# A change to a kernel

A Trainium2 kernel in raw Bass. Each change is traced through the code before it is run; then its result is given, and at the end why.

## The inputs

From the reference program:

~~~python
D_MODEL = 1024
BATCH = 1
SEQ = 256
DEPTH = 1
N_META = 16
CONV_WIDTH = 3
D_CONV = D_MODEL
CONV_GROUPS = 16
SB_HEAD_DIM = 64
SB_HEADS = 16
D_ATTN = SB_HEADS * SB_HEAD_DIM
N_BRANCH = 2
D_IN = 3 * D_CONV + 3 * D_ATTN + N_BRANCH * D_MODEL
D_FF = 2816
Q_BLOCK = 128
RMS_EPS = 1e-6
DEPTH_2 = 2
SSD_WIDTH = D_MODEL
SSD_HEAD_DIM = 64
SSD_HEADS = SSD_WIDTH // SSD_HEAD_DIM
SSD_GROUPS = 2
SSD_HEADS_PER_GROUP = SSD_HEADS // SSD_GROUPS
SSD_STATE = 64
SSD_CONV = 4
SSD_CHUNK = 128
SSD_CONV_DIM = SSD_WIDTH + 2 * SSD_GROUPS * SSD_STATE
GLA_HEADS = 8
GLA_VALUE_WIDTH = D_MODEL
GLA_KEY_WIDTH = D_MODEL // 2
GLA_HEAD_K = GLA_KEY_WIDTH // GLA_HEADS
GLA_HEAD_V = GLA_VALUE_WIDTH // GLA_HEADS
GLA_GATE_RANK = 16
GLA_GATE_NORMALIZER = 16.0
GLA_CHUNK = 64
EVEN_SPLITS = (SSD_WIDTH, SSD_CONV_DIM, SSD_HEADS, GLA_KEY_WIDTH, GLA_KEY_WIDTH, GLA_VALUE_WIDTH, GLA_GATE_RANK, GLA_VALUE_WIDTH)
EVEN_IN_WIDTH = sum(EVEN_SPLITS)
MOBA_HEADS = 16
MOBA_HEAD_DIM = 64
def setup_inputs(seed=0):
    out = dict(first_inputs(seed))
    for name, value in second_inputs(seed + 1).items():
        if name != "x":
            out[name + "_2"] = value
    return out
def setup_inputs(seed=0):
    import zlib
    import numpy as np
    out = dict(_drawn_inputs(seed))
    spreads = {}
    factors = {'b_gate': 7.532,
     'even_norm_2': 3.858,
     'even_conv_b_2': 6.131,
     'even_ssd_norm_2': 7.505,
     'even_gate_b_2': 5.795,
     'even_gla_norm_2': 8.0,
     'odd_norm_2': 8.0,
     'final_norm_2': 20.306,
     'even_d_skip_2': 22.345}
    for name, (base, spread) in spreads.items():
        noise = np.random.default_rng([zlib.crc32(name.encode()), seed]).standard_normal(out[name].shape)
        drawn = base * np.exp(spread * noise) if base else spread * noise
        out[name] = jnp.asarray(drawn.astype(out[name].dtype))
    for name, factor in factors.items():
        out[name] = (out[name] * factor).astype(out[name].dtype)
    return out
~~~

## The kernel

This version passes the check below. Parts that the changes do not touch are left out, as marked.

~~~python
from contextlib import ExitStack
import numpy as np
import concourse.bass as bass
from concourse import mybir
F32 = mybir.dt.float32
F32R = mybir.dt.float32r
I32 = mybir.dt.int32
ALU = mybir.AluOpType
ACT = mybir.ActivationFunctionType
AX_X = mybir.AxisListType.X
P = 128
D = 1024
KT = D // P
META = 16
L = 256
T = META + L
TA = META - 2
# ... lines 18 to 24 left out
LR_ROW = 32
SEG = ((0, 0, TA), (NA, 128, 128), (NA + T - 128, 256, 256))
ZC = NA + (T - 128) + (T - 256)
CC = 256 + 128
# ... lines 29 to 88 left out
BPC = 8
CW = BPC * P
STREAM = tiles_of_stream()
# ... lines 92 to 111 left out
RING = 4
OTHER_BANKS = {("fu", 2): (4,), ("fg", 2): (5,), ("ex", 1): (5,)}
BANK_OF, EARLIER = [], []
for _s, _i, _blocks, _n in STREAM:
# ... lines 116 to 120 left out
def build(nc, xT, params, weights, masks, gate_w2, out, scratch):
    with ExitStack() as ctx:
        def sb(name, cols, dt=F32):
            return ctx.enter_context(nc.sbuf_tensor(name, [P, cols], dt))
        sems = {}
        def S(name):
            if name not in sems:
                sems[name] = ctx.enter_context(nc.semaphore(name))
            return sems[name]
        raw = sb("raw_weights", RAW * CW)
        whi = sb("weights_hi", RING * CW, F32R)
        wlo = sb("weights_lo", RING * CW, F32R)
        xhi_t = sb("x_hi", KT * T, F32R)
        xlo_t = sb("x_lo", KT * T, F32R)
        YW = 3 * KT * NA
        yhi_t = sb("y_hi", YW, F32R)
        ylo_t = sb("y_lo", YW, F32R)
        h_t = sb("hidden", KT * T)
        prm = sb("params", NPARAM)
        msk = sb("masks", MASK_COLS)
        gw2 = sb("gate_w2", 512)
# ... lines 142 to 147 stand in the diff
        ps = ctx.enter_context(nc.psum_tensor("ps", [P, 8, 512], F32))
        def v3(ap, n):
            return ap.rearrange("p (a b) -> p a b", a=n)
        xhi, xlo, H = v3(xhi_t[:], KT), v3(xlo_t[:], KT), v3(h_t[:], KT)
        yhi = yhi_t[:].rearrange("p (s a b) -> p s a b", s=3, a=KT)
        ylo = ylo_t[:].rearrange("p (s a b) -> p s a b", s=3, a=KT)
        fhi, flo = v3(yhi_t[:, 0:FT * L], FT), v3(ylo_t[:, 0:FT * L], FT)
# ... lines 155 to 160 left out
        def mask(name):
            o, n = MASKS[name]
            return msk[:, o:o + n]
# ... lines 164 to 166 left out
        class Area:
            def __init__(self, at=0):
                self.at = at
            def __call__(self, *shape):
                n = int(np.prod(shape))
                ap = arena[:, self.at:self.at + n]
                self.at += n
                assert self.at <= ARENA, self.at
# ... lines 175 to 205 left out
        xs = A5(KT, L)
        gcs = A5(4, L)
        cb = A5(2, CC)
        tkc = v3(scans[:], 2)
        e_q = A5(2, L)
        e_k = A5(2, L)
        vb = A5(2, 2, L)
        th = A5(2, L)
        zs = A5(2, L)
        gs = A5(4, L)
# ... lines 216 to 222 left out
        qe = A10(2, 2, L)
        qg = A10(2, 2, L)
# ... lines 225 to 232 left out
        ka = A10(2, L)
        kb = A10(2, L)
        eg = A10(2, L)
        em = A10(L)
# ... lines 237 to 239 left out
        gtmp = xs[:, 4:8, :]
# ... lines 241 to 266 left out
            def sig(self, ins, name, k=1):
                ins.then_inc(S(name), k)
                self.n[name] = self.n.get(name, 0) + k
                self.last = (name, self.n[name])
                return ins
            def step(self, ins):
                return self.sig(ins, self.own)
            def settle(self):
                if self.last:
                    self.eng.wait_ge(S(self.last[0]), self.last[1])
        def need(eng, name, n):
            if n > 0:
                eng.wait_ge(S(name), n)
        freed = {}
        parts = 0
        for s_, i_, b_, n_ in STREAM:
            f = FIRST_BLOCK[s_, i_]
            for j in range(len(b_)):
                if (f + j) % BPC == BPC - 1:
                    if j == len(b_) - 1:
                        freed[(f + j) // BPC] = ("out_ready", FIRST_OUT[s_, i_] + n_)
                    elif n_ > 1:
# ... lines 289 to 299 left out
        for s_, i_, b_, n_ in STREAM:
            name = {"v": "v_scaled", "gc": "gate_raw", "ga": "gate_raw", "pc": "conv_merged", "pa": "att_merged", "wo": "mout_ready",
                    "fd": "mout_ready", "fu": "u_ready", "fg": "ffn_y", "es": "small_ready", "ez": "z_half",
                    "eg": "z_half", "ev": "v_taken", "eb": "conv_in",
                    "ec": "conv_in", "ex": "conv_in", "eo1": "eo1_taken", "eo2": "h_ready", "mo": "h_ready", "mz": "mz_half"}.get(s_, "out_taken")
            for o in range(n_):
                if name == "h_ready" and s_ == "eo2" and i_ == 0:
# ... lines 307 to 313 stand in the diff
        @block.sync
        def _(sp_):
            half = CW // 2
            cuts = (0, 2 * T, 4 * T, KT * T)
            def load_x(n):
                sp_.dma_start(h_t[:, cuts[n]:cuts[n + 1]], xT[:, cuts[n]:cuts[n + 1]]).then_inc(S(f"load_x{n}"), 16)
# ... lines 320 to 340 left out
        def _(pool):
            g = Steps(pool, "pool_step")
# ... lines 343 to 358 left out
            def ffn_low(i):
                pool.wait_ge(S("ffn_hi"), i + 1)
                g.settle()
                g.sig(nc.gpsimd.tensor_tensor(flo[:, i, :], fy[:, i % 2, :], fhi[:, i, :].bitcast(F32),
                                              ALU.subtract), "ffn_split")
# ... lines 364 to 372 left out
            for buf in (cT, scr2[:, :, 0:3], scans[:], qe, qg, sc):
                g.sig(nc.gpsimd.memset(buf, 0.0), "zeroed")
            add_squares(3 * KT, META)
            def ssd_weights(u):
                for h in (2 * u, 2 * u + 1):
                    pool.wait_ge(S("decay_exp"), h + 1)
                    g.settle()
                    g.sig(nc.gpsimd.tensor_tensor(dec[:, h % 4, :], dec[:, h % 4, :], cb[:, h // 8, :], ALU.mult),
                          "m_ready")
            def ssd_add(u):
                pool.wait_ge(S("sqy_ready"), u + 1)
                g.settle()
                g.sig(nc.gpsimd.tensor_tensor(sqacc, sqacc, sqy[:, u % 2, :], ALU.add), "sum_part")
            def gla_keys(p):
                k = p % 2
                pool.wait_ge(S("gla_exp"), p + 1)
                pool.wait_ge(S("out_taken"), K_TAKEN[p])
                need(pool, "gla_o", p - 1)
                g.settle()
# ... lines 392 to 400 stand in the diff
                    g.step(nc.gpsimd.tensor_tensor(qg[rows, k, e, :], eg[rows, k, :], e_q[rows, k, :], ALU.mult))
# ... lines 402 to 435 stand in the diff
        @block.scalar
        def _(act):
            a = Steps(act, "act_step")
            A = nc.scalar.activation
            def exp_and_ln():
                nc.scalar.preload_act_table_set("natural_log_exp_and_others")
# ... lines 442 to 455 left out
            def feed(tile):
                for _ in chunk_of(tile):
                    split_hi()
            def x_high_of(kt, gain, t0, base):
                act.wait_ge(S("h_ready"), base + kt + 1)
                a.sig(A(xhi[:, kt, t0:T], H[:, kt, t0:T], ACT.Copy, scale=pcol(gain, kt)), "x_hi")
# ... lines 462 to 650 left out
            def tap(tile, ct, dst):
                n = CONVS.index(tile)
                act.wait_ge(S("conv_in"), n + 1)
                a.sig(A(dst, scr2[:, n % 2, 0:L], ACT.Identity, scale=pcol("even_conv", ct),
                        bias=pcol("even_conv_b", ct)), "conv_tap")
# ... lines 656 to 668 left out
            def half_tanh(tile, src):
                if tile in CONVS:
                    act.wait_ge(S("xconv"), CONVS.index(tile) + 1)
                else:
                    act.wait_ge(S("z_half"), taken[FIRST_OUT[tile]][1])
                a.sig(A(th[:, HALF[tile] % 2, :], src, ACT.Tanh), "z_tanh")
# ... lines 675 to 707 left out
            feed(("ev", 0))
            half_tanh(("ex", 0), xs[:, 0, :])
            def decays(u):
                act.wait_ge(S("spread"), 16 * (u + 1))
                need(act, "y_ready", u - 1)
                for h in (2 * u, 2 * u + 1):
                    for t in range(2):
                        w_ = slice(0, L) if t == 0 else slice(L, CC)
                        a.step(A(dec[:, h % 4, w_], bc[:, h % 2, P * t:L], ACT.Relu,
                                 bias=tkc[:, t, LR_ROW + h:LR_ROW + h + 1], scale=-1.0))
                done = a.n["act_step"]
                for n, h in enumerate((2 * u, 2 * u + 1)):
                    act.wait_ge(S("act_step"), done - 2 + 2 * n)
                    a.sig(A(dec[:, h % 4, :], dec[:, h % 4, :], ACT.Exp, scale=-1.0), "decay_exp")
                if u + 1 < KT:
                    spread(u + 1)
            def take_values(p):
                need(act, "gla_o", p - 1)
                for o in range(2):
                    n = FIRST_OUT["ev", p] + o
                    act.wait_ge(S("out_ready"), n + 1)
                    a.sig(A(vb[:, p % 2, o, :], bank(BANK_OF[n])[:, 0:L], ACT.Copy, scale=rcol[:, o:o + 1]), "v_taken")
            def take_keys(p):
                act.wait_ge(S("klT_ready"), p + 1)
                need(act, "kv_ready", p - 1)
                a.sig(A(klt[:, p % 2].rearrange("p a b -> p (a b)"), bank(6)[:, 0:L], ACT.Copy), "klt_ready")
            def ssd_high(u):
                act.wait_ge(S("yz_ready"), u + 1)
                need(act, "sum_part", u - 2)
                a.sig(A(ehi[:, u, :], xs[:, u, :], ACT.Copy, scale=pcol("ssd_norm", u)), "ye_hi")
# ... lines 738 to 750 stand in the diff
                a.sig(A(osq, bank(6), ACT.Square), "gla_sq")
            def gla_rms(p):
                if p < 3:
                    exp_and_ln()
                act.wait_ge(S("gla_sums"), p + 1)
                need(act, "gla_og", 2 * p)
                a.settle()
                a.step(A(orv, bank(4), ACT.Ln, scale=1.0 / P, bias=epsb))
                a.settle()
                a.sig(A(orv, orv, ACT.Exp, scale=-0.5), "gla_rms")
            def gla_high(p):
                for h in (2 * p, 2 * p + 1):
# ... lines 763 to 811 stand in the diff
                ssd_high(u + 1)
                if p < 3:
                    tap(("ex", u + 3), u + 3, xs[:, u + 3, :])
                    feed(("eq", p + 1))
                    half_tanh(("ex", u + 3), xs[:, u + 3, :])
            exp_and_ln()
            gla_squares(3)
# ... lines 819 to 821 left out
            gla_rms(3)
            feed(("eo1", 2))
            gla_high(3)
# ... lines 825 to 836 left out
            def soft_exp(j):
                for h in (2 * j, 2 * j + 1):
                    act.wait_ge(S("m_max"), h + 1)
                    q, s_ = h % 4, mst[:, h % 4, :]
                    a.step(A(pr[:, q, 0:P], pr[:, q, 0:P], ACT.Exp, scale=-1.0, bias=s_[:, 0:1],
# ... lines 842 to 869 left out
            for i in range(KT - 1):
# ... lines 871 to 873 left out
                a.sig(A(fin[:, :, i, :], H[:, i, META:T].rearrange("p (c t) -> p c t", c=2), ACT.Copy,
                        scale=pcol("final_norm", i)), "gained")
            feed(("mo", KT - 1))
            for c in range(2):
                w_ = slice(META + P * c, META + P * c + P)
                act.wait_ge(S("h_ready"), 3 * KT + KT + c)
                a.sig(A(sq[:, KT - 1, w_], H[:, KT - 1, w_], ACT.Square), "sq_ready")
            for c in range(2):
                w_ = slice(META + P * c, META + P * c + P)
# ... lines 883 to 890 left out
        def _(dve):
            d = Steps(dve, "dve_step")
            V = nc.vector
            nxt = [0]
            TT, STT, TS = V.tensor_tensor, V.scalar_tensor_tensor, V.tensor_scalar
            def split_lo():
                c = nxt[0]
                nxt[0] += 1
                if c >= NCHUNKS:
                    return
                dve.wait_ge(S("hi_ready"), c + 1)
                s = c % RING
                d.sig(TT(wlo[:, s * CW:(s + 1) * CW], raw[:, (c % RAW) * CW:(c % RAW + 1) * CW],
                         whi[:, s * CW:(s + 1) * CW].bitcast(F32), ALU.subtract), "lo_ready")
            def feed(tile):
                for _ in chunk_of(tile):
                    split_lo()
# ... lines 908 to 920 left out
            def half_low(c, n):
                dve.wait_ge(S("hi_ready" if n else "hi_half"), c + 1)
                w_ = slice(c * CW + n * half, c * CW + n * half + half)
# ... lines 924 to 1074 left out
            def post_norm(nth, gain_post, gain_pre, base, t0):
# ... lines 1076 to 1086 left out
                def add(kt):
# ... lines 1088 to 1158 left out
            feed(("eb", 0))
# ... lines 1160 to 1163 left out
            def conv_in(tile):
                r = result(tile, 0, L)
                d.settle()
                d.sig(TT(scr2[:, CONVS.index(tile) % 2, 3:3 + L], r, rL, ALU.mult), "conv_in")
            def conv_rest(tile, ct, dst):
                n = CONVS.index(tile)
                dve.wait_ge(S("conv_tap"), n + 1)
                for j in (1, 2, 3):
                    d.settle()
                    ins = STT(out=dst, in0=scr2[:, n % 2, j:L + j], scalar=pcol("even_conv", 10 * j + ct), in1=dst,
                              op0=ALU.mult, op1=ALU.add)
                    d.sig(ins, "xconv") if j == 3 else d.step(ins)
            def z_full(tile, dst, src=None, name="dve_step", rows=slice(0, P)):
                src = dst if src is None else src
                n = HALF[tile]
                dve.wait_ge(S("z_tanh"), n + 1)
                d.sig(STT(out=dst, in0=th[rows, n % 2, :], scalar=1.0, in1=src, op0=ALU.add, op1=ALU.mult), name)
            def gate_sum():
                dve.wait_ge(S("gate_ln"), 1)
                d.sig(TT(gtmp, gtmp, grel, ALU.add), "gate_sp")
            def ssd_weights(u):
                for h in (2 * u, 2 * u + 1):
                    dve.wait_ge(S("decay_exp"), h + 1)
                    d.sig(TT(dec[:, h % 4, :], dec[:, h % 4, :], cb[:, h // 8, :], ALU.mult), "m_ready")
# ... lines 1188 to 1195 stand in the diff
            d.step(TT(scans[0:16, :], small2[0:16, :], small1[0:16, :], ALU.add))
            d.step(TS(acol[0:16, 1:2], acol[0:16, 0:1], -1.0, None, ALU.mult))
            d.settle()
            d.step(TS(small2[0:16, :], scans[0:16, :], acol[0:16, 1:2], None, ALU.mult))
            d.settle()
            d.sig(V.tensor_tensor_scan(acs[0:16, :], mask("ones")[0:16, 0:L], small2[0:16, :], 0.0, ALU.mult, ALU.add),
                  "acs_ready")
            d.settle()
            d.sig(V.tensor_copy(scans[LR_ROW:LR_ROW + 16, :], acs[0:16, :]), "scans_ready")
            feed(("ec", 0))
            conv_rest(("eb", 0), 8, bT)
            conv_in(("ex", 0))
            feed(("ex", 0))
            conv_rest(("ec", 0), 9, cvo)
            conv_in(("ex", 1))
            feed(("ex", 1))
            def take_queries(p):
                r = result(("eq", p), 0, L)
                need(dve, "gla_qk", p - 1)
                d.sig(STT(out=e_q[:, p % 2, :], in0=r, scalar=0.125, in1=rL, op0=ALU.mult, op1=ALU.mult), "out_taken")
            def take_keys(p):
                r = result(("ek", p), 0, L)
                d.sig(TT(e_k[:, p % 2, :], r, rL, ALU.mult), "out_taken")
            def z_half(tile, dst):
                r = result(tile, 0, L)
                d.settle()
                d.sig(STT(out=dst, in0=r, scalar=0.5, in1=rL, op0=ALU.mult, op1=ALU.mult), "z_half")
            def ssd_args(u):
                dve.wait_ge(S("xT_ready"), u + 1)
                d.settle()
                dtv = tkc[:, :, 2 * u:2 * u + 2].unsqueeze(3).to_broadcast([P, 2, 2, 64])
                d.sig(TT(xd.rearrange("p t (h c) -> p t h c", c=64),
                         bank(5)[:, 0:L].rearrange("p (t h c) -> p t h c", t=2, c=64), dtv, ALU.mult), "xd_ready")
            def ssd_y(u):
                dve.wait_ge(S("y_ready"), u + 1)
                d.sig(STT(out=xs[:, u, :], in0=xs[:, u, :], scalar=pcol("d_skip", u), in1=bank(5)[:, 0:L],
                          op0=ALU.mult, op1=ALU.add), "ssd_y")
            def gate_y(u):
                d.settle()
                d.sig(TT(xs[:, u, :], xs[:, u, :], zs[:, u % 2, :], ALU.mult), "yz_ready")
            def ssd_low(u):
                dve.wait_ge(S("ye_hi"), u + 1)
                d.sig(STT(out=elo[:, u, :], in0=xs[:, u, :], scalar=pcol("ssd_norm", u),
                          in1=ehi[:, u, :].bitcast(F32), op0=ALU.mult, op1=ALU.subtract), "ye_split")
            def gla_scores(p):
                dve.wait_ge(S("sc_ready"), p + 1)
                for t in range(2):
                    ins = V.copy_predicated(sc[:, t, :], mask("chunk").bitcast(I32), bank(6)[:, L * t:L * t + L])
                    d.sig(ins, "sc_taken") if t else d.step(ins)
            def gla_states(p):
                dve.wait_ge(S("kv_ready"), p + 1)
                kv = [bank((6, 4)[n % 2])[:, P * n:P * n + P] for n in range(3)]
                d.step(V.tensor_copy(st[:, 0, :], kv[0]))
                for n in (1, 2):
                    d.settle()
                    ins = STT(out=st[:, n, :], in0=st[:, n - 1, :], scalar=eg[:, p % 2, 64 * n + 63:64 * n + 64],
                              in1=kv[n], op0=ALU.mult, op1=ALU.add)
                    d.sig(ins, "st_ready") if n == 2 else d.step(ins)
            def gla_norm(p):
                dve.wait_ge(S("gla_rms"), p + 1)
                for hh in range(2):
                    w_ = slice(L * hh, L * hh + L)
                    ins = STT(out=orv[:, w_], in0=bank(6)[:, w_], scalar=pcol("gla_norm"), in1=orv[:, w_],
# ... lines 1259 to 1261 left out
                for hh in range(2):
                    g_ = gs[:, (2 * p + hh) % 4, :]
                    d.sig(TT(g_, g_, orv[:, L * hh:L * hh + L], ALU.mult), "gla_og")
            def gla_low(p):
                for h in (2 * p, 2 * p + 1):
                    dve.wait_ge(S("go_hi"), h + 1)
                    d.sig(TT(elo[:, KT + h, :], gs[:, h % 4, :], ehi[:, KT + h, :].bitcast(F32), ALU.subtract),
                          "go_split")
            take_queries(0)
            take_keys(0)
            z_full(("eb", 0), bT, name="xsilu")
            for g_ in range(2):
                r = slice(64 * g_, 64 * g_ + 64)
                z_full(("ec", 0), cT[r, g_, :], cvo[r], "xsilu" if g_ else "dve_step", r)
            feed(("eq", 0))
            feed(("ek", 0))
            conv_rest(("ex", 0), 0, xs[:, 0, :])
            for g_ in range(2):
                dve.wait_ge(S("cb_ready"), g_ + 1)
                d.sig(TT(cb[:, g_, :], bank(4 + g_)[:, 0:CC], mask("causal"), ALU.mult), "cb_taken")
# ... lines 1282 to 1291 stand in the diff
                    take_keys(p)
                    feed(("ek", p))
                    feed(("ev", p))
                    ssd_y(u)
                    z_half(("ez", u), zs[:, 0, :])
# ... lines 1297 to 1330 stand in the diff
                feed(("ez", u + 1))
                ssd_low(u)
                if p < 3:
                    z_full(("ex", u + 2), xs[:, u + 2, :], name="xsilu")
                z_half(("eg", u + 1), gs[:, (u + 1) % 4, :])
                ssd_y(u + 1)
                gla_scores(p)
                feed(("eg", u + 1))
                z_full(("ez", u + 1), zs[:, 1, :])
                gate_y(u + 1)
                z_full(("eg", u + 1), gs[:, (u + 1) % 4, :])
                ssd_low(u + 1)
                if p == 1:
                    decay_sums(1)
                if p < 3:
                    conv_in(("ex", u + 3))
                gla_states(p)
                if p < 3:
                    feed(("ex", u + 3))
                    conv_rest(("ex", u + 3), u + 3, xs[:, u + 3, :])
            def residual(stage, then):
                for i in range(KT):
                    r = result((stage, i), 0, L)
                    d.settle()
                    d.sig(TT(H[:, i, META:T], r, H[:, i, META:T], ALU.add), "h_ready")
# ... lines 1356 to 1394 left out
            def scores_max(j):
                dve.wait_ge(S("s_ready"), j + 1)
                for h in (2 * j, 2 * j + 1):
                    s_, t_ = pr[:, h % 4, :], mst[:, h % 4, :]
                    b_ = bank(4 + 2 * (j % 2) + h % 2)
                    for t in range(2):
                        w_ = slice(0, P) if t == 0 else slice(P, CC)
                        ins = V.tensor_tensor_reduce(out=s_[:, w_], in0=b_[:, w_], in1=mask("causal_neg")[:, w_],
                                                     scale=-1.0, scalar=3.0e38, op0=ALU.add, op1=ALU.min,
                                                     accum_out=t_[:, t:t + 1])
                        d.sig(ins, "m_max") if t else d.step(ins)
            def normalise(j):
# ... lines 1407 to 1411 left out
                for h in (2 * j, 2 * j + 1):
                    s_, t_ = pr[:, h % 4, :], mst[:, h % 4, :]
                    for t in range(2):
                        w_ = slice(0, P) if t == 0 else slice(P, CC)
# ... lines 1416 to 1468 left out
            for c in range(2):
                w_ = slice(META + P * c, META + P * c + P)
# ... lines 1471 to 1477 left out
        def _(pe):
# ... lines 1479 to 1485 left out
            def project(tile, hi, lo, a, b, ready=None, toks=None):
# ... lines 1487 to 1490 left out
                for j in range(0, nb, step):
                    c, kt = (f + j) // BPC, j // step
                    at = (c % RING) * CW + ((f + j) % BPC) * P
# ... lines 1494 to 1517 left out
            def project_together(tiles, hi, lo, spans, ready_hi, ready_lo, after=None):
                for tile in tiles:
                    bank_free(FIRST_OUT[tile])
                for kt in range(KT):
                    ready_hi(kt)
                    for passes in (((whi, hi), (wlo, hi)), ((whi, lo),)):
                        if len(passes) == 1:
                            ready_lo(kt)
                        for tile, (a, b) in zip(tiles, spans):
# ... lines 1527 to 1529 left out
                            at = (c % RING) * CW + kt * P
# ... lines 1531 to 1543 left out
            def post_sums(nth, base, t0):
# ... lines 1545 to 1549 left out
                for c, (b_, a0, a1) in enumerate(parts):
# ... lines 1551 to 1554 left out
                    mm(b_[:, 0:a1 - a0], ones, sq[:, KT - 1, a0:a1], start=False, stop=True).then_inc(
# ... lines 1556 to 1569 left out
            toksL = [(META, META + P), (META + P, T)]
# ... lines 1571 to 1590 left out
            def scores(p):
                pe.wait_ge(S("out_taken"), Q_TAKEN[p])
                need(pe, "loga_taken", 2 * p)
                for n, (c0, k0, t0) in enumerate(SEG):
                    for e in range(2):
                        rows = slice(64 * e, 64 * e + 64)
# ... lines 1597 to 1599 left out
            def survive(p):
                pe.wait_ge(S("neg_masks"), 2)
                c1, c2 = SEG[1][0], SEG[2][0]
                for n, part in enumerate((f_hi, f_lo)):
                    for e in range(2):
                        pe.wait_ge(S("f_lo" if n else "f_hi"), 2 * p + e + 1)
                        zb, f_ = bank(4 + e), part[:, e, :]
                        at = (4 + e) * 512 + 256 - TA
# ... lines 1608 to 1615 left out
            def attend(p):
                pe.wait_ge(S("a_ready"), 2 * p + 2)
                need(pe, "att_split", p - 1)
                for n, (c0, k0, t0) in enumerate(SEG):
                    for e in range(2):
                        rows = slice(64 * e, 64 * e + 64)
# ... lines 1622 to 1702 left out
            pe.wait_ge(S("xsilu"), 2)
# ... lines 1704 to 1709 left out
            def turn_x(u):
                pe.wait_ge(S("xsilu"), 2 + u + 1)
                need(pe, "ssd_y", u)
                for t in range(2):
                    ins = tr(bank(5)[:, P * t:P * t + P], xs[:, u, P * t:P * t + P], ident)
                ins.then_inc(S("xT_ready"), 1)
            def ssd_heads(u):
                pe.wait_ge(S("xd_ready"), u + 1)
                for h in (2 * u, 2 * u + 1):
                    pe.wait_ge(S("m_ready"), h + 1)
                    rows = slice(64 * (h % 2), 64 * (h % 2) + 64)
                    for t in range(2):
                        ins = mm(bank(5)[rows, P * t:L], xd[:, t, rows], dec[:, h % 4, (0, L)[t]:(L, CC)[t]],
                                 start=t == 0, stop=t == 1, skip_group_check=True)
                ins.then_inc(S("y_ready"), 1)
# ... lines 1725 to 1727 left out
            def turn_keys(p):
                pe.wait_ge(S("gla_kl"), p + 1)
                need(pe, "gla_on", p)
                for t in range(2):
                    ins = tr(bank(6)[:, P * t:P * t + P], kb[:, p % 2, P * t:P * t + P], ident)
                ins.then_inc(S("klT_ready"), 1)
            def gla_scores(p):
                pe.wait_ge(S("gla_qk"), p + 1)
                pe.wait_ge(S("gla_ka"), 1)
                pe.wait_ge(S("klt_ready"), p + 1)
                for t in range(2):
                    ins = mm(bank(6)[:, L * t:L * t + L], ka[:, p % 2, P * t:P * t + P],
                             qe[:, p % 2, :, P * t:P * t + P], start=True, stop=True)
                ins.then_inc(S("sc_ready"), 1)
            def gla_kv(p):
                pe.wait_ge(S("sc_taken"), p + 1)
                pe.wait_ge(S("v_taken"), 2 * p + 2)
                need(pe, "gla_rms", p)
                for n in range(3):
                    rows = slice(64 * (n % 2), 64 * (n % 2) + 64)
                    for e in range(2):
                        ins = mm(bank((6, 4)[n % 2])[64 * e:64 * e + 64, P * n:P * n + P],
                                 klt[rows, p % 2, n // 2, 64 * e:64 * e + 64], vb[rows, p % 2, n // 2, P * e:P * e + P],
                                 start=True, stop=True, skip_group_check=True)
                ins.then_inc(S("kv_ready"), 1)
            def gla_out(p):
# ... lines 1754 to 1759 left out
                for n in (1, 2, 3):
                    ins = mm(ob[:, :, 64 * n:64 * n + 64], st[:, n - 1, :], qg[:, p % 2, :, 64 * n:64 * n + 64],
                             start=False, stop=n == 3, skip_group_check=True)
                ins.then_inc(S("gla_o"), 1)
            def gla_sums(p):
                pe.wait_ge(S("gla_sq"), p + 1)
                mm(bank(4), ones, osq, start=True, stop=True).then_inc(S("gla_sums"), 1)
# ... lines 1767 to 1773 stand in the diff
                    project(("ek", p), xhi, xlo, META, T)
                    gla_out(p - 1)
                    project(("ev", p), xhi, xlo, META, T, toks=toksL)
# ... lines 1777 to 1782 stand in the diff
                if p:
                    turn_keys(p)
                else:
                    pe.wait_ge(S("cb_taken"), 2)
                    turn_x(0)
                if p < 3:
                    project(("ex", u + 2), xhi, xlo, META, T)
                if p == 0:
                    ssd_heads(0)
                project(("ez", u + 1), xhi, xlo, META, T)
                if p:
                    ssd_heads(u + 1)
# ... lines 1795 to 1809 stand in the diff
                if kt == 5:
                    gla_out(3)
            project_together([("eo1", i) for i in range(3)], ehi, elo, [(0, L)] * 3,
                             lambda kt: pe.wait_ge(S("ye_hi"), kt + 1),
                             lambda kt: pe.wait_ge(S("ye_split"), kt + 1), last_scan)
            ssd_sums()
            project(("eo1", 3), ehi, elo, 0, L)
            gla_sums(3)
# ... lines 1818 to 1826 left out
            rinv_by_token(toksL, 7).then_inc(S("rinv_T"), 1)
            for i in range(2):
                project(("mv", i), xhi, xlo, META, T, toks=toksL)
            pe.wait_ge(S("rcol3"), 1)
            MQ = [taken[FIRST_OUT["mq", p]][1] for p in range(KT)]
            def m_scores(j):
                pe.wait_ge(S("out_taken"), MQ[j])
                need(pe, "mo_ready", j - 1)
                for t in range(2):
                    for e in range(2):
                        rows = slice(64 * e, 64 * e + 64)
                        ins = mm(bank(4 + 2 * (j % 2) + e)[:, (0, P)[t]:(P, CC)[t]], mqp[rows, j % 2, P * t:P * t + P],
# ... lines 1839 to 1847 left out
            def m_attend(j):
                pe.wait_ge(S("p_taken"), 2 * j + 2)
                b_ = bank(4 + 2 * (j % 2))
                for t, (c0, c1) in enumerate(((0, L), (L, CC))):
                    for e in range(2):
                        h, rows = 2 * j + e, slice(64 * e, 64 * e + 64)
# ... lines 1854 to 1960 left out
~~~

## The check

Each version is built for the chip and then run in the instruction-level simulator with its race detector on. The run must end, and the outputs must be finite and agree with the reference within bounds. A version can fail by a data race, a semaphore race, a deadlock, NaN or inf, wrong values, a read of memory that it has not written, or a refusal by the build. The simulator fills memory that was never written with NaN and refuses most reads of bytes that still belong to an earlier tile.

## Change 1, to the kernel above

~~~diff
--- before.py
+++ after.py
@@ -142,6 +142,7 @@
         rinv = sb("rinv", T)
         rpost = sb("rinv_post", T)
         rcol = sb("rinv_by_token", 4)
+        decay_cols = sb("decay_columns", 48)[:].rearrange("p (k i c) -> p k i c", k=3, i=4)
         arena = sb("arena", ARENA)
         acol = sb("decay_rate", 2)
         scans = sb("dt_and_cumsum", 256)
@@ -307,7 +308,10 @@
                     cnt[name] = 2 * KT
                 cnt[name] = cnt.get(name, 0) + 1
                 taken[FIRST_OUT[s_, i_] + o] = (name, cnt[name])
-        HALF = {t: n for n, t in enumerate((s_, i_) for s_, i_, b_, n_ in STREAM if s_ in ("eb", "ec", "ex", "ez", "eg"))}
+        FIRST_HALF = [("eb", 0), ("ec", 0), ("ex", 0), ("ex", 1), ("ex", 2), ("ez", 0), ("eg", 0), ("ex", 3), ("ez", 1),
+                      ("eg", 1)]
+        HALF = {t: n for n, t in enumerate(FIRST_HALF + [(s_, i_) for s_, i_, b_, n_ in STREAM
+                                                         if s_ in ("ex", "ez", "eg") and (s_, i_) not in FIRST_HALF])}
         CONVS = [t for t in HALF if t[0] in ("eb", "ec", "ex")]
         K_TAKEN = [taken[FIRST_OUT["ek", p]][1] for p in range(4)]
         STORES = ((0, 0, 2), (0, 2, 5), (0, 5, KT), (1, 0, 4), (1, 4, KT))
@@ -392,9 +396,8 @@
                 g.sig(nc.gpsimd.tensor_tensor(kb[:, k, :], kb[:, k, :], e_k[:, k, :], ALU.mult), "gla_kl")
             def gla_products(p):
                 k = p % 2
-                if p:
-                    g.settle()
-                    g.step(nc.gpsimd.tensor_tensor(ka[:, k, :], ka[:, k, :], e_k[:, k, :], ALU.mult))
+                g.settle()
+                g.step(nc.gpsimd.tensor_tensor(ka[:, k, :], ka[:, k, :], e_k[:, k, :], ALU.mult))
                 for e in range(2):
                     rows = slice(64 * e, 64 * e + 64)
                     g.settle()
@@ -402,34 +405,14 @@
                     g.settle()
                     ins = nc.gpsimd.tensor_tensor(qe[rows, k, e, :], em[rows], e_q[rows, k, :], ALU.mult)
                     g.sig(ins, "gla_qk") if e else g.step(ins)
-            def gla_args(p):
-                pool.wait_ge(S("decay_sum"), 2 * (p // 2) + 2)
-                need(pool, "sc_ready", p - 1)
-                g.settle()
-                k = p % 2
-                gv = gcs[:, p, :].rearrange("p (c t) -> p c t", t=64)
-                g.step(nc.gpsimd.tensor_tensor(ka[:, k, :].rearrange("p (c t) -> p c t", t=64), gv,
-                                               gv[:, :, 32:33].to_broadcast([P, 4, 64]), ALU.subtract))
-                g.sig(nc.gpsimd.tensor_tensor(kb[:, k, :].rearrange("p (c t) -> p c t", t=64),
-                                              gv[:, :, 63:64].to_broadcast([P, 4, 64]), gv, ALU.subtract), "gla_arg")
             pool.wait_ge(S("cb_taken"), 2)
-            for p in range(4):
-                if p:
-                    ssd_weights(2 * p)
-                else:
-                    gla_args(0)
-                if p:
-                    gla_keys(p)
-                else:
-                    pool.wait_ge(S("gla_exp"), 1)
+            for p in range(1, 4):
+                ssd_weights(2 * p)
+                gla_keys(p)
                 gla_products(p)
-                if p:
-                    ssd_add(2 * p - 1)
-                    ssd_weights(2 * p + 1)
-                if p:
-                    ssd_add(2 * p)
-                if p < 3:
-                    gla_args(p + 1)
+                ssd_add(2 * p - 1)
+                ssd_weights(2 * p + 1)
+                ssd_add(2 * p)
             ssd_add(KT - 1)
             add_squares(5 * KT, META)
             add_squares(6 * KT, META)
@@ -738,13 +721,14 @@
                 a.sig(A(sqy[:, u % 2, :] if u else sqacc, xs[:, u, :], ACT.Square), "sqy_ready")
             def gla_exps(p):
                 k = p % 2
-                act.wait_ge(S("gla_arg"), p + 1)
+                act.wait_ge(S("gla_bias"), p // 2 + 1)
                 need(act, "gla_qk", p)
+                need(act, "sc_ready", p - 1)
                 need(act, "st_ready", p - 1)
-                a.step(A(em, ka[:, k, :], ACT.Exp, scale=-1.0 / 16))
-                a.step(A(kb[:, k, :], kb[:, k, :], ACT.Exp, scale=-1.0 / 16))
-                a.settle()
-                a.step(A(ka[:, k, :], ka[:, k, :], ACT.Exp, scale=1.0 / 16))
+                for n, (dst, scale) in enumerate(((kb[:, k, :], 1.0 / 16), (ka[:, k, :], 1.0 / 16), (em, -1.0 / 16))):
+                    for c in range(4):
+                        w_ = slice(64 * c, 64 * c + 64)
+                        a.step(A(dst[:, w_], gcs[:, p, w_], ACT.Exp, scale=scale, bias=decay_cols[:, n, p, c:c + 1]))
                 a.sig(A(eg[:, k, :], gcs[:, p, :], ACT.Exp, scale=-1.0 / 16), "gla_exp")
             def gla_squares(p):
                 act.wait_ge(S("gla_o"), p + 1)
@@ -763,49 +747,68 @@
                     act.wait_ge(S("gla_og"), h + 1)
                     a.sig(A(ehi[:, KT + h, :], gs[:, h % 4, :], ACT.Copy), "go_hi")
             decays(0)
-            for p in range(4):
+            take_values(0)
+            feed(("ez", 0))
+            half_tanh(("ex", 1), xs[:, 1, :])
+            feed(("eg", 0))
+            decays(1)
+            feed(("ex", 2))
+            gla_exps(0)
+            feed(("ez", 1))
+            tap(("ex", 2), 2, xs[:, 2, :])
+            take_keys(0)
+            feed(("eg", 1))
+            half_tanh(("ex", 2), xs[:, 2, :])
+            feed(("ex", 3))
+            half_tanh(("ez", 0), zs[:, 0, :])
+            act.wait_ge(S("xsilu"), 5)
+            half_tanh(("eg", 0), gs[:, 0, :])
+            decays(2)
+            tap(("ex", 3), 3, xs[:, 3, :])
+            feed(("eq", 1))
+            for p in range(1, 4):
                 u = 2 * p
-                if p:
-                    feed(("ek", p))
+                feed(("ek", p))
+                if p == 1:
+                    gla_exps(1)
+                    take_values(1)
+                    feed(("ev", 1))
+                    half_tanh(("ex", 3), xs[:, 3, :])
+                    gla_squares(0)
+                    half_tanh(("ez", 1), zs[:, 1, :])
+                    act.wait_ge(S("xsilu"), 6)
+                    half_tanh(("eg", 1), gs[:, 1, :])
+                    ssd_high(0)
+                    decays(3)
+                    ssd_high(1)
+                    gla_rms(0)
+                    feed(("ez", 2))
+                    half_tanh(("ez", 2), zs[:, 0, :])
+                else:
                     gla_squares(p - 1)
                     gla_exps(p)
                     feed(("ev", p))
-                take_values(p)
-                if p:
+                    take_values(p)
                     gla_rms(p - 1)
-                feed(("ez", u))
-                if p:
+                    feed(("ez", u))
                     half_tanh(("ez", u), zs[:, 0, :])
                     decays(u + 1)
-                    feed(("eg", u))
-                    half_tanh(("eg", u), gs[:, u % 4, :])
-                else:
-                    half_tanh(("ex", 1), xs[:, 1, :])
-                    decays(1)
-                    feed(("eg", 0))
-                    half_tanh(("ez", 0), zs[:, 0, :])
-                    gla_exps(0)
-                    half_tanh(("eg", 0), gs[:, 0, :])
-                if p:
-                    gla_high(p - 1)
-                    take_keys(p)
+                feed(("eg", u))
+                half_tanh(("eg", u), gs[:, u % 4, :])
+                gla_high(p - 1)
+                take_keys(p)
                 if p < 3:
                     feed(("ex", u + 2))
                 ssd_high(u)
                 if p < 3:
                     tap(("ex", u + 2), u + 2, xs[:, u + 2, :])
                 feed(("ez", u + 1))
-                if p == 0:
-                    take_keys(0)
                 if p < 3:
                     half_tanh(("ex", u + 2), xs[:, u + 2, :])
                 half_tanh(("ez", u + 1), zs[:, 1, :])
-                if p == 0:
-                    feed(("eg", 1))
                 if p < 3:
                     decays(u + 2)
-                if p:
-                    feed(("eg", u + 1))
+                feed(("eg", u + 1))
                 half_tanh(("eg", u + 1), gs[:, (u + 1) % 4, :])
                 if p < 3:
                     feed(("ex", u + 3))
@@ -1188,8 +1191,12 @@
             def decay_sums(n):
                 dve.wait_ge(S("gate_sp"), 1)
                 for i in (2 * n, 2 * n + 1):
-                    d.sig(V.tensor_tensor_scan(gcs[:, i, :], mask("restart"), gtmp[:, i, :], 0.0, ALU.mult, ALU.add),
-                          "decay_sum")
+                    d.step(V.tensor_tensor_scan(gcs[:, i, :], mask("restart"), gtmp[:, i, :], 0.0, ALU.mult, ALU.add))
+                d.settle()
+                at = gcs[:, 2 * n:2 * n + 2, :].rearrange("p i (c t) -> p i c t", t=64)
+                for k, (t, scale) in enumerate(((63, -1.0 / 16), (32, -1.0 / 16), (32, 1.0 / 16))):
+                    ins = TS(decay_cols[:, k, 2 * n:2 * n + 2, :], at[:, :, :, t], scale, None, ALU.mult)
+                    d.sig(ins, "gla_bias") if k == 2 else d.step(ins)
             conv_in(("eb", 0))
             conv_in(("ec", 0))
             dve.wait_ge(S("dt_ln"), 1)
@@ -1282,10 +1289,68 @@
             z_full(("ex", 0), xs[:, 0, :], name="xsilu")
             split_lo()
             conv_rest(("ex", 1), 1, xs[:, 1, :])
-            for p in range(4):
+            def first_products():
+                dve.wait_ge(S("gla_exp"), 1)
+                d.sig(TT(kb[:, 0, :], kb[:, 0, :], e_k[:, 0, :], ALU.mult), "gla_kl")
+                d.sig(TT(ka[:, 0, :], ka[:, 0, :], e_k[:, 0, :], ALU.mult), "gla_ka")
+                for e in range(2):
+                    rows = slice(64 * e, 64 * e + 64)
+                    d.step(TT(qg[rows, 0, e, :], eg[rows, 0, :], e_q[rows, 0, :], ALU.mult))
+                    ins = TT(qe[rows, 0, e, :], em[rows], e_q[rows, 0, :], ALU.mult)
+                    d.sig(ins, "gla_qk") if e else d.step(ins)
+            def gate_both(u):
+                z_full(("ez", u), zs[:, u % 2, :])
+                z_full(("eg", u), gs[:, u % 4, :])
+                gate_y(u)
+            dve.wait_ge(S("tkc_ready"), 1)
+            ssd_args(0)
+            ssd_weights(0)
+            split_lo()
+            z_full(("ex", 1), xs[:, 1, :], name="xsilu")
+            z_half(("ez", 0), zs[:, 0, :])
+            feed(("ez", 0))
+            ssd_y(0)
+            gate_sum()
+            decay_sums(0)
+            feed(("eg", 0))
+            z_half(("eg", 0), gs[:, 0, :])
+            ssd_weights(1)
+            ssd_args(1)
+            conv_in(("ex", 2))
+            feed(("ex", 2))
+            first_products()
+            z_half(("ez", 1), zs[:, 1, :])
+            feed(("ez", 1))
+            conv_rest(("ex", 2), 2, xs[:, 2, :])
+            ssd_y(1)
+            z_half(("eg", 1), gs[:, 1, :])
+            gla_scores(0)
+            z_full(("ex", 2), xs[:, 2, :], name="xsilu")
+            feed(("eg", 1))
+            conv_in(("ex", 3))
+            ssd_args(2)
+            gla_states(0)
+            feed(("ex", 3))
+            for p in range(1, 4):
                 u = 2 * p
-                if p:
-                    take_queries(p)
+                take_queries(p)
+                if p == 1:
+                    take_keys(1)
+                    gate_both(0)
+                    feed(("eq", 1))
+                    conv_rest(("ex", 3), 3, xs[:, 3, :])
+                    ssd_y(2)
+                    feed(("ek", 1))
+                    z_full(("ex", 3), xs[:, 3, :], name="xsilu")
+                    gate_both(1)
+                    feed(("ev", 1))
+                    z_half(("ez", 2), zs[:, 0, :])
+                    ssd_args(3)
+                    ssd_low(0)
+                    feed(("ez", 2))
+                    ssd_low(1)
+                    gla_norm(0)
+                else:
                     feed(("eq", p))
                     z_full(("ex", u + 1), xs[:, u + 1, :], name="xsilu")
                     ssd_args(u)
@@ -1297,34 +1362,14 @@
                     gla_norm(p - 1)
                     feed(("ez", u))
                     ssd_args(u + 1)
-                    z_half(("eg", u), gs[:, u % 4, :])
-                else:
-                    dve.wait_ge(S("tkc_ready"), 1)
-                    ssd_args(0)
-                    ssd_weights(0)
-                    split_lo()
-                    z_half(("ez", 0), zs[:, 0, :])
-                    z_full(("ex", 1), xs[:, 1, :], name="xsilu")
-                    gate_sum()
-                    decay_sums(0)
-                    ssd_y(0)
-                    ssd_weights(1)
-                    feed(("ez", 0))
-                    z_half(("eg", 0), gs[:, 0, :])
-                    ssd_args(1)
-                    dve.wait_ge(S("gla_exp"), 1)
-                    d.sig(TT(kb[:, 0, :], kb[:, 0, :], e_k[:, 0, :], ALU.mult), "gla_kl")
+                z_half(("eg", u), gs[:, u % 4, :])
                 feed(("eg", u))
-                if p == 0:
-                    d.sig(TT(ka[:, 0, :], ka[:, 0, :], e_k[:, 0, :], ALU.mult), "gla_ka")
                 z_full(("ez", u), zs[:, 0, :])
                 gate_y(u)
                 z_full(("eg", u), gs[:, u % 4, :])
-                if p:
-                    gla_low(p - 1)
+                gla_low(p - 1)
                 if p < 3:
                     conv_in(("ex", u + 2))
-                if p < 3:
                     feed(("ex", u + 2))
                     conv_rest(("ex", u + 2), u + 2, xs[:, u + 2, :])
                 z_half(("ez", u + 1), zs[:, 1, :])
@@ -1767,7 +1812,16 @@
             pe.wait_ge(S("tkc_ready"), 1)
             for p in range(4):
                 u = 2 * p
-                if p:
+                if p == 1:
+                    project(("eq", 1), xhi, xlo, META, T)
+                    gla_scores(0)
+                    project(("ek", 1), xhi, xlo, META, T)
+                    turn_x(2)
+                    gla_kv(0)
+                    project(("ev", 1), xhi, xlo, META, T, toks=toksL)
+                    ssd_heads(2)
+                    gla_out(0)
+                elif p:
                     project(("eq", p), xhi, xlo, META, T)
                     turn_x(u)
                     gla_kv(p - 1)
@@ -1777,6 +1831,8 @@
                     ssd_heads(u)
                     gla_sums(p - 1)
                 project(("ez", u), xhi, xlo, META, T)
+                if p == 1:
+                    gla_sums(0)
                 if p:
                     turn_x(u + 1)
                 project(("eg", u), xhi, xlo, META, T)
@@ -1795,15 +1851,13 @@
                 else:
                     turn_x(1)
                 project(("eg", u + 1), xhi, xlo, META, T)
-                if p == 0:
-                    turn_keys(0)
-                    ssd_heads(1)
-                else:
+                if p:
                     gla_scores(p)
                 if p < 3:
                     project(("ex", u + 3), xhi, xlo, META, T)
                 if p == 0:
-                    gla_scores(0)
+                    ssd_heads(1)
+                    turn_keys(0)
             def last_scan(kt):
                 if kt == 2:
                     gla_kv(3)
~~~

### Trace

1. Hunks in order.
- New SBUF tensor `decay_cols` [P,3,4,4], 48 fp32 columns.
- `HALF` reordered through `FIRST_HALF`; `CONVS` follows. Touches the `z_tanh` counts and the `th` slots.
- Pool `gla_products`: the `if p` is removed. `gla_args` (waits `decay_sum`, `sc_ready`) is removed. The loop runs p=1..3 and loses the `gla_exp` wait.
- Act `gla_exps`: waits `gla_bias`, `sc_ready`; writes `kb`, `ka`, `em` from `gcs` with a bias column.
- Act schedule: trip 0 unrolled, trip 1 special.
- DVE `decay_sums`: writes `decay_cols`, signals `gla_bias`.
- DVE schedule: `first_products` (takes `qg`/`qe` for p=0 from Pool), `gate_both`, new order.
- PE: `gla_scores(0)`, `turn_x(2)`, `gla_kv(0)`, `ssd_heads(2)`, `gla_out(0)`, `gla_sums(0)`, `ssd_heads(1)`, `turn_keys(0)` move. Banks 4, 5, 6.

2. Values. kb was exp(-(g63-g)/16); now scale 1/16 and bias -g63/16, the same. ka is exp((g-g32)/16) with k=1 bias -g32/16. em is exp(-(g-g32)/16) with k=2 bias +g32/16. `decay_sums(0)` writes columns p=0,1 and `decay_sums(1)` p=2,3; the wait `p // 2 + 1` matches. The `d.settle()` orders the scans before the `TS` reads. A [P,1] fp32 bias is legal. The tensor adds 192 bytes per partition.

3. `HALF` order: eb0=0, ec0=1, ex0=2, ex1=3, ex2=4, ez0=5, eg0=6, ex3=7, ez1=8, eg1=9, then ez2=10, eg2=11. Act issues `half_tanh` as ex1, ex2, ez0, eg0, ex3, ez1, eg1, ez2, eg2, which agrees. DVE `z_full` reads in the same order. `CONVS` stays eb0, ec0, ex0, ex1, ex2, ex3.

4. Does a tanh overwrite a `th` slot (n%2) before DVE read entry n-2?
- ex2 (4): waits `xconv`>=5, after `z_full(ex0)` on DVE.
- ez0 (5): `z_half`>=1 comes after `z_full(ex1)`, which was moved ahead for this.
- eg0 (6): `xsilu`>=5 is ex2's read.
- ex3 (7): `xconv`>=6 comes after `gate_both(0)`, which also covers ez1 (8).
- eg1 (9): `xsilu`>=6 is ex3's read.
- ez2 (10): its `z_half` follows `gate_both(1)`.
Each slot has its closing wait.

5. PE order is now: ez0, eg0, `turn_x(0)`, ex2, `ssd_heads(0)`, ez1, `turn_x(1)`, eg1, ex3, `ssd_heads(1)`, `turn_keys(0)`, eq1, `gla_scores(0)`, ek1, `turn_x(2)`, `gla_kv(0)`, and so on. The diff leaves eg0, `turn_x(0)`, ex2 and ez1 where they were; only the tail of trip 0 and trip 1 move.

6. DVE order from the unrolled block: `ssd_args(0)`, `ssd_weights(0)`, `z_half(ez0)`, `ssd_y(0)`, `decay_sums(0)`, `feed(eg0)`, `z_half(eg0)`, `ssd_weights(1)`, `ssd_args(1)`, `conv_in(ex2)`, `feed(ex2)`, `first_products`, `z_half(ez1)`, `feed(ez1)`, `conv_rest(ex2)`, `ssd_y(1)`, `z_half(eg1)`, `gla_scores(0)`, `z_full(ex2)`, `feed(eg1)`, `conv_in(ex3)`.

7. Can DVE `ssd_args(1)` be met? It waits `xT_ready`>=2, given by PE `turn_x(1)`, which follows `project(ez1)`. Each projection needs its PSUM bank free (`bank_free`). ex2's result is taken by `conv_in(ex2)`, after `ssd_args(1)`. If ez1 used ex2's bank a cycle would form. `OTHER_BANKS` and bank 7, 4–6 usage leave banks for rotation, but the `BANK_OF` rule is left out. In the old order DVE took ex2 after `ssd_args(1)` too, with the same PE order up to `turn_x(1)`, so that edge is unchanged by the diff.

8. Can DVE `gla_scores(0)` be met? It waits `sc_ready`>=1. PE gives that only after projecting eg1, ex3 and eq1. Two dependencies remain.
- Banks: ex3 is taken by `conv_in(ex3)` and eq1 by `take_queries(1)`, both after `gla_scores(0)`. eg1 is taken before. Two outstanding results need two rotating banks; the tiles before them, ez1 and eg1, are already taken. A rotation of two or more suffices.
- Weights: eq1 needs its chunk split (`lo_ready`) before DVE blocks.

9. Count the DVE splits. The ring has `RING = 4` slots and a chunk is `BPC = 8` blocks, one K=1024 tile. `feed(tile)` splits once per chunk of the tile, so it runs ahead of PE by a fixed lead. The slot of chunk c is free once chunk c-4 is consumed, so `feed(X)` naturally splits up to chunk X+4. The two bare `split_lo()` calls sit between `feed(ek0)` and `feed(ez0)`; both stand for ev0 in both versions. Before `gla_scores(0)` DVE has run `feed(ez1)` and not `feed(eg1)`. eq1 is ez1+3 (eg1, ex3, eq1). With a lead of 3 or 4 it is split. Act runs `feed(ez1)` after `gla_exps(0)`, which DVE enables earlier. The exact lead is in lines left out.

10. Does Act block the same chain? Act after `feed(ez1)`: `tap(ex2)` (needs `conv_in(ex2)`, done), then `take_keys(0)` waits `klT_ready`>=1. That comes from PE `turn_keys(0)` after ex3 and `ssd_heads(1)`. ex3 is ez1+2, split by then. `ssd_heads(1)` needs `xd_ready`>=2 and `m_ready`>=4, both earlier on DVE; `decays(1)` precedes on Act. `turn_keys(0)` needs `gla_kl`>=1 from `first_products`. `klt_ready` then releases PE `gla_scores(0)`, so the chain completes.

11. Pool now starts with `ssd_weights(2)`, waiting `decay_exp`>=5. `decays(2)` is later than DVE's `ssd_weights(1)`, because Act first waits `xsilu`>=5. So Pool's `m_ready` increments 5, 6 follow DVE's 1–4. It writes `dec` slots 0,1 after `need(y_ready, 1)`. Pool `gla_keys(1)` waits `gla_exp`>=2, and `gla_exps(1)` waits `gla_qk`>=1 from DVE, so `gla_kl` and `gla_qk` increments stay ordered.

12. `first_products` moves `qg`/`qe` writes to DVE. Pool zeroes them with `memset(buf, 0.0)` signalling `zeroed`; before, the same engine wrote them after `g.settle()`. Is DVE ordered after those memsets? DVE already writes `cT`, `scans` and reads `scr2[:, :, 0:3]`, all in the same list, so it waits on `zeroed`. The value of that wait is left out. `qe`, `qg`, `sc` are the last three, and `sc` is written by DVE `copy_predicated`, so some path to the full count exists before `gla_scores(0)`; whether it precedes `first_products` is not shown. `e_q` slot 0 was written by DVE with later settles between.

13. `gla_exps` overwrites: `kb` slot k was read by `turn_keys(p-2)`, which precedes `sc_ready`>=p-1 on PE. `ka` is covered by the same new wait. `em` by `gla_qk`>=p; `eg` by `st_ready` and `gla_qk`. `decay_sums(1)` writes disjoint columns.

14. `gate_both`: `gate_y` settles on the later `z_full`, covering both. `z_half(ez2)` settles before overwriting `zs[:,0]`. Act `ssd_high(0)`, `(1)` wait `yz_ready`; u=0 writes `sqacc`, u=1 `sqy[:,1]`. Pool `ssd_add(1)` sits after `gla_products(1)`, reachable. `take_values(1)` needs no `gla_o`. Bank 5: `turn_x(2)` waits `ssd_y`>=2; `ssd_heads(2)` waits `xd_ready`>=3. Bank 6: `gla_kv(0)` waits `sc_taken`>=1. `gla_sums(0)` writes bank 4 after `gla_sq`, hence after `gla_states(0)`. Act `gla_squares(0)` precedes the ez1 tanh and needs `gla_o`; `gla_out(0)` needs only `st_ready` and ev1's bank. `take_values(1)` comes earlier and needs ev1, split by DVE `feed(ex3)` at lead 4.

15. Weighing. No printed line gives a certain fault. The open points are the split lead (deadlock) and the `zeroed` count (race). The riskiest new access is Act writing `ka`/`kb` directly, closed by `need(act, "sc_ready", p - 1)`, with `th` closed by the two `xsilu` waits. The forecast is a pass.

Verdict before the run: it passes the check (chance of passing: 62 in 100).

### Result

The version failed with a data race.

~~~text
RaceCondition: Serialization hazard (Pool instruction with Q7 core 0 reading SBUF partitions 64-79 then Pool instruction with Q7 core 4 reading SBUF partitions 64-79): the earlier instruction is Pool instruction #79 and engine Pool is only synchronized with Pool instructions through #78 when the current instruction issues; two Q7 cores both reading, or both writing, the same 16 SBUF partitions at the same time can corrupt data and hang the Pool engine (seen on trn2 hardware). Make the Pool engine wait for the earlier instruction's completion before it issues the current one.
Earlier instruction:
I-767 :  PL TensorTensor wait:S[pool_step]>=14 out=[dt.float32@arena_set+1138440:[[17600, 64], [1, 256]]] in=[dt.float32@arena_set+1141768:[[17600, 64], [1, 256]], dt.float32@arena_set+1130496:[[17600, 64], [1, 256]]] op=AluOpType.mult  update:S[gla_qk]++1
Current instruction:
I-770 :  PL TensorTensor wait:S[gla_qk]>=1 out=[dt.float32@rinv_post_set:[[272, 128], [1, 256]]] in=[dt.float32@rinv_post_set:[[272, 128], [1, 256]], dt.float32@arena_set+10496:[[17600, 128], [1, 256]]] op=AluOpType.add  update:S[sum_part]++1
~~~

## Trying a fix

I-767 is the `qe` product at `e` = 1 in `gla_products(1)`: it starts at partition 64, so core 0 serves 64-79. I-770 is `ssd_add(1)` over 128 partitions from 0, where core 4 serves them. Its `g.settle()` waits `gla_qk`>=1, because `sig` counts only Pool's own increments. The change moved pair 0's `gla_qk` to DVE's `first_products`, so that first increment already meets the wait; I-767 supplies the second. A repair must start Pool's count at DVE's contribution, which corrects every later settle. The same slip stands for `gla_kl` (one DVE increment) and, unless a left-out line sets it, `m_ready` (four from `ssd_weights(0)` and `(1)`); there the neighbouring operands start at partition 0, which likely hid it. All three are seeded before Pool's loop.

~~~diff
--- before.py
+++ after.py
@@ -407,4 +407,5 @@
                     g.sig(ins, "gla_qk") if e else g.step(ins)
             pool.wait_ge(S("cb_taken"), 2)
+            g.n.update({"m_ready": 4, "gla_kl": 1, "gla_qk": 1})
             for p in range(1, 4):
                 ssd_weights(2 * p)
~~~

`ssd_add(1)` now settles on `gla_qk`>=2, which only I-767's completion can supply, and pairs 2 and 3 settle on 3 and 4. The stronger waits count increments of DVE work that precedes Pool's, so they add no cycle, and no memory is added. The remaining risk is a later fault in the reordered first two trips that this stop hid, such as a deadlock over weight splits or a bank race. That keeps the odds below certainty. Chance of passing: 77 in 100.

The patched version passed the check.

The run confirms the cure: `ssd_add(1)` now waits for Pool's own last `gla_qk`. It was not run on a chip. The `gla_kl` and `m_ready` offsets were not tested alone, and the reported race does not need them. Whether a left-out line already set either of them is not shown, so that the same slip "stands for `gla_kl`" was not certain either. "A repair must start Pool's count at DVE's contribution" is too strong: `pool.wait_ge(S("gla_qk"), p + 1)` after the products would also do.

## Why change 1 failed

The rule is the message's: two Q7 cores must not both read, or both write, the same 16 partitions at once. The Trainium skill, "GPSIMD Engine Reference", confirms that consecutive Pool instructions are not a barrier. Before the change Pool signalled `gla_qk` for all four pairs, so its own count equalled the semaphore's value and each `settle()` on `gla_qk` was exact. The `gla_kl` and first `m_ready` signals came from DVE in the passing kernel too. The message reports corruption and hangs on trn2.

The trace in hindsight. Step 11 stopped short. It closed with "so `gla_kl` and `gla_qk` increments stay ordered". That holds, but the step did not ask whether Pool's `g.settle()` still waited for Pool's own last instruction. Step 1 noted that `first_products` "takes `qg`/`qe` for p=0 from Pool", yet no step recounted `g.n["gla_qk"]`.

Step 14 visited `ssd_add(1)` and asked only whether it was "reachable". Step 15's "No printed line gives a certain fault" was therefore false, and its list of open points left out this wait. Step 14's "`gla_out(0)` needs only `st_ready` and ev1's bank" was too narrow as well: PE reaches `gla_out(0)` only after `ssd_heads(2)`, which waits `m_ready`>=6 and so Pool's `ssd_weights(2)`. That omission did not cause the fault.

Step 12's worry about `zeroed` was no fault: the patched version leaves `first_products` as it is. Steps 8 to 10 found no deadlock, and the patched version keeps that order and passes.

To carry over. When a signal on a shared semaphore moves to another engine, recount every per-engine counter that a `settle()`-style wait uses, and check that the waited value still includes that engine's own increment.
